# A change to a kernel

A Trainium2 kernel in raw Bass. Each change is traced through the code before it is run; then its result is given, and at the end why.

## The inputs

From the reference program:

~~~python
D_MODEL = 1024
BATCH = 1
SEQ = 512
DEPTH = 2
CHUNK = 64
N_META = 16
N_EVEN = (DEPTH + 1) // 2
N_ODD = DEPTH // 2
EPS = 1e-6
D_FF = 4 * D_MODEL
HG_HEADS = 4
HG_K = 128
HG_V = (D_MODEL // 2) // HG_HEADS
HG_KW = HG_HEADS * HG_K
HG_VW = HG_HEADS * HG_V
MLA_HEADS = 4
NOPE = 128
ROPE = 64
V_DIM = (D_MODEL // 2) // MLA_HEADS
QK_DIM = NOPE + ROPE
Q_RANK = 256
KV_RANK = 256
ROPE_THETA = 10000.0
Q_BLOCK = 128
IN_SPLITS = (HG_KW, 2 * HG_KW, 2 * HG_KW + HG_VW, 2 * HG_KW + 2 * HG_VW,
             2 * HG_KW + 2 * HG_VW + Q_RANK, 2 * HG_KW + 2 * HG_VW + Q_RANK + KV_RANK)
IN_COLS = 2 * HG_KW + 2 * HG_VW + Q_RANK + KV_RANK + ROPE
POOL_WINDOWS = (2, 4, 8, 16)
POOL_GROUPS = len(POOL_WINDOWS)
POOL_G = D_MODEL // POOL_GROUPS
DEPTH_2 = 1
N_MEM = 256
N_MIXERS = 3
MIXER_W = D_MODEL
GDN_DK = 128
GDN_DV = 128
GDN_HEADS = MIXER_W // GDN_DV
GDN_KW = GDN_HEADS * GDN_DK
GDN_VW = GDN_HEADS * GDN_DV
GDN_QKV = 2 * GDN_KW + GDN_VW
CONV_K = 4
ML_DQK = 64
def setup_inputs(seed=0):
    out = dict(first_inputs(seed))
    for name, value in second_inputs(seed + 1).items():
        if name != "x":
            out[name + "_2"] = value
    return out
def setup_inputs(seed=0):
    import zlib
    import numpy as np
    out = dict(_drawn_inputs(seed))
    spreads = {}
    factors = {'mlp_norm': 2.962,
     'hgrn_out_norm': 21.592,
     'mla_q_a_norm': 8.0,
     'mla_kv_a_norm': 8.0,
     'q_norm': 8.0,
     'k_norm': 8.0,
     'mem_norm_2': 26.268,
     'norm_pre_mix_2': 2.854,
     'norm_post_mix_2': 27.687,
     'norm_pre_ffn_2': 17.197,
     'norm_post_ffn_2': 37.112,
     'gdn_out_norm_2': 54.472,
     'pool_scale': 3.38}
    for name, (base, spread) in spreads.items():
        noise = np.random.default_rng([zlib.crc32(name.encode()), seed]).standard_normal(out[name].shape)
        drawn = base * np.exp(spread * noise) if base else spread * noise
        out[name] = __import__('jax').numpy.asarray(drawn.astype(out[name].dtype))
    for name, factor in factors.items():
        out[name] = (out[name] * factor).astype(out[name].dtype)
    return out
~~~

## The kernel

This version passes the check below. Parts that the changes do not touch are left out, as marked.

~~~python
import math
from contextlib import ExitStack
import concourse.bass as bass
import numpy as np
from concourse import mybir
F32 = mybir.dt.float32
LNEXP = "natural_log_exp_and_others"
FR = mybir.dt.float32r
U32 = mybir.dt.uint32
ALU = mybir.AluOpType
ACT = mybir.ActivationFunctionType
AXX = mybir.AxisListType.X
P = 128
D = 1024
KT = D // P
META = 16
SEQ = 512
L = META + SEQ
# ... lines 19 to 22 left out
NOPE, ROPE, RANK = 128, 64, 256
QK = NOPE + ROPE
# ... lines 25 to 27 left out
LEVELS = 7
MT = 4 * META
UNITS = HEADS * NCH
NMEM = 256
# ... lines 32 to 34 left out
FREE = 1
# ... lines 36 to 38 left out
VEC = {}
# ... lines 40 to 43 left out
    VEC[_n] = _at
    _at += _w
NVEC = _at
# ... lines 47 to 55 left out
BLOCK0, TILE0 = {}, {}
# ... lines 57 to 72 left out
ADDS = [7, 7, 6, 7, 6, 6, 0, 6]
SUMS = [1, 1, 1, 1, 1, 1, KT, 1]
# ... lines 75 to 82 left out
def build(nc, xT, memT, W, vecs_d, masks_d, rope_d, gates_d, out):
    ctx = ExitStack()
    with ctx:
# ... lines 86 to 108 left out
        H = place("H", [P, KT, L], F32)
# ... lines 110 to 113 left out
        R = [place(f"R{c}", [P, L], F32) for c in range(2)]
        SQ = [place(f"SQ{c}", [P, L], F32) for c in range(2)]
        R2 = place("R2", [P, L], F32)
        L2R = [R[1], R2]
        vecs = place("vecs", [P, NVEC], F32)
        masks = place("masks", [P, LEVELS + 5, P], F32)
        zero = place("zero", [P, 1], F32)
        eps = place("eps", [P, 1], F32)
# ... lines 122 to 125 left out
        ones = masks[:, LEVELS + 2, :]
# ... lines 127 to 159 left out
        RL, SB, TD = [RL0, RL1], [SB0, SB1], [SB0, SB1]
# ... lines 161 to 181 left out
        def total(m):
            return total_a if m < 5 else total_b
# ... lines 184 to 208 left out
        FH, FL, FO, GA0, GA1, GS0, GS1, GC0, GC1 = region(
            S0, ("FH", [P, 11, L], FR), ("FL", [P, 11, L], FR), ("FO", [P, KT, L], F32), ("GA0", [P, L], F32),
            ("GA1", [P, L], F32), ("GS0", [P, L], F32), ("GS1", [P, L], F32), ("GC0", [P, L], F32), ("GC1", [P, L], F32))
        GA, GS, GC = [GA0, GA1], [GS0, GS1], [GC0, GC1]
        ps = ctx.enter_context(nc.psum_tensor("ps", [P, 8, 512], F32))
# ... lines 214 to 218 left out
        tile_done = sem("tile_done")
        evac = [sem(f"evac{c}") for c in range(2)]
        consts_in, vecs_in, rope_in = sem("consts_in"), sem("vecs_in"), sem("rope_in")
        x_in = [sem(f"x_in{c}") for c in range(4)]
        zero_set = sem("zero_set")
        h_final, sq_done, sq_added = sem("h_final"), sem("sq_done"), sem("sq_added")
        sq_summed, r_ready = sem("sq_summed"), sem("r_ready")
        uh_done, u_done, r2_done = sem("uh_done"), sem("u_done"), sem("r2_done")
        relu2_done, hh_done, hid_done = sem("relu2_done"), sem("hh_done"), sem("hid_done")
        out_done = sem("out_done")
        passed = sem("passed")
        X = {n: sem("hg_" + n) for n in ("silu", "f", "d", "k", "lt", "lth", "ltl", "D", "E", "dk", "eb", "EQ", "A", "am", "vt",
                                         "vtc", "kd", "qb", "kt", "ktc", "st", "S", "o", "osq", "on", "or", "og", "oh",
                                         "end")}
        MX = {n: sem("meta_" + n) for n in ("pe", "act", "dve")}
        M = {n: sem("mla_" + n) for n in ("qa", "ksq", "kx", "kturn", "ks", "rope", "sq", "sum", "cn", "chi", "r", "c", "q", "qsum",
                                          "rr", "x", "turn", "s", "sc", "max", "exp", "p", "t", "tc", "pv", "o", "oh",
                                          "end")}
        N = {n: sem(n) for n in ("mem_sq", "mem_sum", "mem_r", "mem_hi", "mem_lo", "mem_vt", "mem_vtc", "dd",
                                 "conv", "conv_silu", "ab", "ab_row", "ab_in", "ab_hi", "ab_lo", "ab_x", "ab_ln", "ab_g", "ab_exp",
                                 "l2_sq", "l2_sum", "l2_r", "l2_done", "ma_s", "ma_o",
                                 "ma_end", "om_hi", "om_lo", "y_t", "f_silu", "f_hh",
                                 "f_hid", "y_out")}
        G = {n: sem("gd_" + n) for n in ("clear", "gb", "dec", "kk", "w", "inv", "vt", "vtc", "kt", "kg", "kq", "pt",
                                         "base", "a", "ac", "p", "up", "ks", "r", "qs", "qc", "y", "yc", "kv", "st",
# ... lines 244 to 248 left out
            v = (ap if len(ap.shape) == 2 else ap).rearrange("p (b s m) -> p b s m", s=2, m=m)
            return v[:, :, 0, :], v[:, :, 1, :]
        def evacuated(t):
            return evac[t % 2], t // 2 + 1 + FREE
        from_one = [N["conv_silu"]] + evac
        block = ctx.enter_context(nc.Block())
        @block.sync
        def _(sp):
            sp.dma_start(H[:, 0:2, :], xT[:, 0:2, :]).then_inc(x_in[0], 16)
            sp.dma_start(vecs[:, :], vecs_d).then_inc(vecs_in, 16)
# ... lines 259 to 267 stand in the diff
                sp.wait_ge(*ready)
                sp.dma_start(raw[s % NB][:, :, :], W[s]).then_inc(raw_in[s % NB], 16)
            def refills(first, last):
                with sp.Fori(first // NB, last // NB) as i:
                    for c in range(NB):
                        sp.wait_ge(w_lo, NB * i + c - NB + 1)
                        sp.dma_start(raw[c][:, :, :], W[bass.ds(NB * i + c, 1), :, :, :].rearrange("a p s e -> p (a s) e")
                                     ).then_inc(raw_in[c], 16)
            gin, end = BLOCK0["gin"] // SLOT + NB, BLOCK0["wout2"] // SLOT + NB
            refills(NB, gin // NB * NB)
            for s in range(gin // NB * NB, gin):
                refill(s, w_lo, s - NB + 1)
            sp.wait_ge(h_final, 16)
            sp.dma_start(spill, H[:, :, META:L]).then_inc(x_in[0], 16)
            for s in range(gin, end):
                refill(s, tile_done, TILE0["gin"] + s - gin + 1)
            sp.wait_ge(G["o"], 8)
            sp.dma_start(H[:, :, META:L], spill).then_inc(x_in[1], 16)
            full = -(-end // NB) * NB
# ... lines 287 to 296 stand in the diff
            pool.memset(eps[:, :], EPS).then_inc(zero_set, 1)
            pool.wait_ge(zero_set, 2)
            pool.wait_ge(N["ab_in"], 16)
            pool.tensor_tensor(ABH[:, :, :], ABW[:, :, :], zero[:, 0:1].rearrange("p (a b) -> p a b", a=1
                               ).to_broadcast([P, KT, 16]), ALU.add).then_inc(N["ab_hi"], 1)
            pool.wait_ge(N["ab_hi"], 1)
            pool.tensor_tensor(ABL[:, :, :], ABW[:, :, :], ABH[:, :, :].bitcast(F32), ALU.subtract
                               ).then_inc(N["ab_lo"], 1)
            for y in range(2 * HEADS):
                pool.wait_ge(M["q"], y + 1)
                a = SQ[y % 2][0:ROPE, :]
                pool.tensor_tensor(a, a, (SR[y % 2] if y < HEADS else KSQ)[:, :], ALU.add).then_inc(M["qa"], 1)
            pool.wait_ge(N["conv"], 24)
            pool.wait_ge(N["conv_silu"], 24 + FREE)
# ... lines 311 to 313 left out
            pool.wait_ge(tile_done, TILE0["wout2"])
# ... lines 315 to 319 left out
            for e in range(KT):
                pool.wait_ge(N["y_t"], e + 1)
                he = H[:, e, META:L]
                pool.tensor_tensor(he, he, GT[e % 2][:, META:L], ALU.add).then_inc(h_final, 1)
        @block.tensor
        def _(pe):
            class Stream:
                pos, tile, slots, tiles = 0, 0, 0, 0
            st = Stream()
            def take():
                s, b = st.pos // SLOT, st.pos % SLOT
                if b == 0:
                    pe.wait_ge(w_lo, s + 1 + st.slots)
                st.pos += 1
                gin = BLOCK0["gin"] <= st.pos - 1 < BLOCK0["wout2"]
                return whi[s % NB][:, b, :], (rlo if gin else wlo)[s % NB][:, b, :]
            def passes(dst, wh, wl, xh, xl, start, stop_):
                for n, (a, b) in enumerate(((wh, xh), (wh, xl), (wl, xh))):
                    mm = pe.matmul(dst, a, b, start=start and n == 0, stop=stop_ and n == 2)
                return mm
            def loop(n, blocks, tiles, body):
                assert blocks % (NB * SLOT) == 0 and tiles % 2 == 0
                pos, tile = st.pos, st.tile
# ... lines 343 to 348 left out
            def tile(ks, n, xh, xl, m=P, before=None, mid=None):
                t = st.tile
                pe.wait_ge(evac[t % 2], t // 2 + FREE + st.tiles // 2)
                dst = psum(t, n, m)
                for k in range(ks):
                    if before:
                        before(k)
                    wh, wl = take()
                    if n == L:
                        a, b = tok(xh(k), n), tok(xl(k), n)
                        for h in range(2):
                            mm = passes(dst[:, h, :], wh[:, 0:m], wl[:, 0:m], a[:, h, :], b[:, h, :], k == 0,
                                        k == ks - 1)
                    else:
                        mm = passes(dst, wh[:, 0:m], wl[:, 0:m], tok(xh(k), n), tok(xl(k), n), k == 0, k == ks - 1)
                    if mid and k == ks // 2 - 1:
                        mid()
                mm.then_inc(tile_done, 1)
                st.tile += 1
            def split_input(m):
                return lambda k: pe.wait_ge(u_done, 8 * (m - (m > 5)) + k + 1)
            def norm_sum(m):
                def ones_product(x, start, stop):
                    if m >= 3:
                        return pe.matmul(ps[:, 4, :], ones, x[:, META:L], start=start, stop=stop)
                    for h in range(2):
                        mm = pe.matmul(ps[:, 4 + h, 0:HALF], ones, x[:, h * HALF:(h + 1) * HALF], start=start, stop=stop)
                    return mm
                pe.wait_ge(sq_added, sum(ADDS[:m + 1]))
                mm = ones_product(total(m), True, ADDS[m] == KT - 1)
                if ADDS[m] < KT - 1:
                    pe.wait_ge(sq_done, KT * (m + 1))
                    mm = ones_product(SQ[1], False, True)
                mm.then_inc(sq_summed, 1)
            def norm_part(m, k):
                pe.wait_ge(sq_done, KT * m + k + 1)
                pe.matmul(ps[:, 4, :], ones, SQ[k % 2][:, META:L], start=k == 0, stop=k == KT - 1
                          ).then_inc(sq_summed, 1)
            def u(k):
                return UH[:, k, :]
            def ul(k):
                return UL[:, k, :]
            def mlp(m, n, layer):
                def quarter(q, first=False):
                    for j in range(8):
                        tile(KT, n, u, ul, before=split_input(m - 1) if j == 0 else None)
                    for e in range(8):
# ... lines 396 to 398 left out
                        tile(8, n, lambda f: HH[:, f, :], lambda f: HL[:, f, :], before=hid_wait)
# ... lines 400 to 416 left out
            def hgrn_decays(h, half):
                pe.wait_ge(X["ltl"], h + 1)
                if half:
                    pe.wait_ge(X["E"], LEVELS * h + 4)
                elif h:
                    pe.wait_ge(X["E"], LEVELS * h)
# ... lines 423 to 426 left out
                mm.then_inc(X["D"], 1)
            def hgrn_sums(h):
# ... lines 429 to 432 left out
                mm.then_inc(X["D"], 1)
            def hgrn_scores(h, l):
# ... lines 435 to 437 left out
                else:
                    pe.wait_ge(X["EQ"], LEVELS * h + l)
# ... lines 440 to 459 left out
            def hgrn_states(h):
# ... lines 461 to 463 left out
                mm.then_inc(X["st"], 1)
# ... lines 465 to 477 left out
            def hgrn_norm(h):
                pe.wait_ge(X["osq"], h + 1)
                pe.wait_ge(X["S"], h + 1)
                pe.matmul(ps[:, 6, :], ones, ZH[:, 12 + h, META:L], start=True, stop=True).then_inc(X["on"], 1)
# ... lines 482 to 509 left out
            def meta_norm():
                pe.wait_ge(MX["act"], 5)
                pe.matmul(ps[:, 7, MT:2 * MT], ones, MSQR[:, :], start=True, stop=True).then_inc(MX["pe"], 1)
            def hgrn():
# ... lines 514 to 517 left out
                for h in range(HEADS):
# ... lines 519 to 551 left out
                        hgrn_keys_turned(0)
                    else:
                        hgrn_states(h)
                    if h + 1 < HEADS:
                        hgrn_decays(h + 1, 0)
                    if h == 0:
                        meta_outputs()
                    hgrn_scores(h, 7)
                    if h == 0:
# ... lines 561 to 571 stand in the diff
                if k % 2 == 0:
                    wh, wl = take()
                c = ROPE * (k % 2)
                for h in range(2):
                    mm = passes(psum(t, L, ROPE)[:, h, :], wh[:, c:c + ROPE], wl[:, c:c + ROPE],
                                tok(u(k), L)[:, h, :], tok(ul(k), L)[:, h, :], k == 0, k == KT - 1)
            mm.then_inc(tile_done, 1)
            st.tile += 1
            def z_tile(x, mid=None):
                assert st.tile == FT["z%d" % x]
                tile(KT, L, u, ul, mid=mid)
            def csum(x):
                pe.wait_ge(M["sq"], x + 1)
                for g in range(2):
                    mm = pe.matmul(ps[:, 4 + 2 * (x // 2) + g, 0:HALF], ones, SQ[x % 2][:, g * HALF:(g + 1) * HALF],
                                   start=x % 2 == 0, stop=x % 2 == 1)
                mm.then_inc(M["sum"], 1)
# ... lines 589 to 603 left out
            for h in range(HEADS):
                tile(2, L, lambda k: CHI[:, k, :], lambda k: CLO[:, k, :])
                t = st.tile
                pe.wait_ge(evac[t % 2], t // 2 + FREE)
                wh, wl = take()
# ... lines 609 to 613 left out
                mm.then_inc(tile_done, 1)
# ... lines 615 to 648 left out
            for c in range(NCH):
                t, (q0, n, _) = st.tile, span(c)
                pe.wait_ge(evac[t % 2], t // 2 + FREE)
# ... lines 652 to 655 left out
                mm.then_inc(tile_done, 1)
# ... lines 657 to 747 left out
            pe.wait_ge(*evacuated(TILE0["memkv"] + 6))
            pe.wait_ge(*evacuated(TILE0["memkv"] + 7))
# ... lines 750 to 767 left out
            def gate_sums():
                pe.wait_ge(N["ab_g"], 1)
                pe.matmul(ps[:, 7, 128:160], upper, AB[:, 0, :], start=True, stop=True)
                pe.matmul(ps[:, 7, 160:192], ones, AB[:, 0, :], start=True, stop=True).then_inc(N["ab"], 1)
# ... lines 772 to 781 left out
            def head_norm(y, bank):
# ... lines 783 to 793 left out
                pe.matmul(ps[:, bank, :], ones, SQ[y % 2][:, META:L], start=True, stop=True).then_inc(N["l2_sum"], 1)
# ... lines 795 to 817 left out
            def values_turned(j):
                c, g = j // 2, j % 2
                if j == 0:
                    pe.wait_ge(N["conv_silu"], 24 + FREE)
# ... lines 822 to 824 left out
            def between(j):
                def hook(k):
                    if (j, k) == (1, 0):
                        gate_sums()
                    if (j, k) == (9, 4):
                        head_norm(0, 4)
                        head_norm(1, 5)
                    if (j, k) == (10, 2):
                        head_norm(2, 6)
                        head_norm(3, 7)
                    if (j, k) == (12, 0):
                        decay(0)
                        decay(1)
                    if (j, k) == (12, 6):
                        decay(2)
                        decay(3)
                    if (j, k) == (15, 2):
                        head_norm(4, 4)
                        head_norm(5, 5)
                    if (j, k) == (16, 0):
                        head_norm(6, 6)
                        head_norm(7, 7)
                    if (j, k) == (18, 0):
                        decay(4)
                        decay(5)
                    if (j, k) == (18, 6):
                        decay(6)
                        decay(7)
                    if (j, k) == (19, 4):
                        keys(0)
                        keys(1)
                    if (j, k) == (20, 2):
                        keys(2)
                        keys(3)
                    if (j, k) == (21, 2):
                        keys(4)
                        keys(5)
                    if (j, k) == (22, 2):
                        keys(6)
                        keys(7)
                    if 25 <= j < 29 and k == 0:
                        head_norm(8 + 2 * (j - 25), 4)
                        head_norm(9 + 2 * (j - 25), 5)
                    if 28 <= j and k == 4:
                        values_turned(j - 28)
                return hook
# ... lines 871 to 962 left out
            def state_keys(c, g):
                pe.wait_ge(G["st"], 2 * (c - 1) + g + 1)
# ... lines 965 to 1029 left out
                        pe.wait_ge(G["lo"], 8)
                return hook
            for e in range(KT):
                tile(12, SEQ, lambda k: OMH[:, k, :] if k < HEADS else YH[:, k - HEADS, :],
                     lambda k: OML[:, k, :] if k < HEADS else YL[:, k - HEADS, :], before=mixed(e))
            norm_sum(5)
            def first_input(k):
                norm_part(6, k)
                split_input(6)(k)
# ... lines 1039 to 1050 stand in the diff
                if ready:
                    act.wait_ge(*ready)
                if ADDS[m]:
                    if k >= 3:
                        act.wait_ge(sq_added, sum(ADDS[:m]) + k - 2)
                elif k >= 2:
                    act.wait_ge(sq_summed, sum(SUMS[:m]) + k - 1)
                dst = SQ[k % 2] if k or not ADDS[m] else total(m)
                c = META if m >= 3 else 0
                act.activation(dst[:, c:L], src[:, c:L], ACT.Square).then_inc(sq_done, 1)
            def rstd(m, n=D):
                act.wait_ge(sq_summed, sum(SUMS[:m + 1]))
                r = R[m % 2]
                if m >= 3:
                    r = r[:, META:L]
                    act.activation(r, ps[:, 4, :], ACT.Ln, bias=eps[:, 0:1], scale=1.0 / n)
                else:
                    r = r[:, :]
                    act.activation(tok(r, L), ps[:, 4:6, 0:HALF], ACT.Ln, bias=eps[:, 0:1], scale=1.0 / n)
                act.drain()
                act.activation(r, r, ACT.Exp, scale=-0.5).then_inc(r_ready, 1)
            def hi(m, k, vec):
                g = vecs[:, VEC[vec] + k:VEC[vec] + k + 1]
                c = META if m >= 3 else 0
                act.activation(UH[:, k, c:L], H[:, k, c:L], ACT.Copy, scale=g).then_inc(uh_done, 1)
            class Head:
                slot = 0
            def weights_hi(t, tiles=0, slots=0, to=None):
                to = to or min(END_OF[t] // SLOT + NB, NSLOTS)
                while Head.slot < to:
                    s = Head.slot
                    act.wait_ge(raw_in[s % NB], slots * (16 // NB) + 16 * (s // NB + 1))
                    if s >= NB:
                        act.wait_ge(tile_done, last_tile(s - NB) + 1 + tiles)
                    act.activation(whi[s % NB][:, :, :], raw[s % NB][:, :, :], ACT.Copy).then_inc(w_hi, 1)
                    Head.slot += 1
            act.preload_act_table_set(LNEXP)
            act.wait_ge(vecs_in, 16)
            act.wait_ge(zero_set, 2)
            for k in range(KT):
                if k % 2 == 0:
                    act.wait_ge(x_in[k // 2], 16)
                hi(0, k, "mix0")
# ... lines 1094 to 1102 stand in the diff
            def c_square(x):
                if x >= 2:
                    act.wait_ge(M["sum"], x - 1)
                act.wait_ge(*evacuated(FT["c%d" % x]))
                act.activation(SQ[x % 2][:, :], CZ[:, x, :], ACT.Square).then_inc(M["sq"], 1)
            def c_rstd(x):
                r = (R2, R[1])[x]
                act.wait_ge(M["sum"], 2 * x + 2)
                act.activation(tok(r[:, :], L), ps[:, 4 + 2 * x:6 + 2 * x, 0:HALF], ACT.Ln, bias=eps[:, 0:1],
                               scale=1.0 / RANK)
                act.drain()
                act.activation(r[:, :], r[:, :], ACT.Exp, scale=-0.5).then_inc(M["r"], 1)
            def c_hi(x):
                act.wait_ge(M["cn"], x + 1)
                act.activation(CHI[:, x, :], CZ[:, x, :], ACT.Copy).then_inc(M["chi"], 1)
# ... lines 1118 to 1125 left out
            act.activation(KSQ[:, :], KR[:, :], ACT.Square).then_inc(M["ksq"], 1)
# ... lines 1127 to 1134 left out
            def head_square(y):
                if y >= 2:
                    act.wait_ge(M["qsum"], y - 1)
                if y < HEADS:
                    act.wait_ge(*evacuated(FT["qn%d" % y]))
                    act.wait_ge(*evacuated(FT["qr%d" % y]))
                    act.activation(SR[y % 2][:, :], QR[:, y, :], ACT.Square)
# ... lines 1142 to 1144 left out
                act.activation(SQ[y % 2][:, :], a, ACT.Square).then_inc(M["q"], 1)
            def head_rstd(y):
# ... lines 1147 to 1153 left out
                act.activation(a, a, ACT.Exp, scale=-0.5).then_inc(M["rr"], 1)
                if y + 2 < 2 * HEADS:
                    head_square(y + 2)
            def values_out(c):
                t, n = FT["vt%d" % c], META if c == 0 else P
                act.wait_ge(tile_done, t + 1)
                act.activation(VT[0:n, c, :], psum(t, SEQ, n), ACT.Copy).then_inc(evac[t % 2], 1)
# ... lines 1161 to 1181 left out
            def exps(x):
# ... lines 1183 to 1187 left out
                act.activation(PP[x % 2][0:n, 0:nk], flat[0:n, 2048:2048 + nk], ACT.Exp, bias=stat[0:n, j:j + 1],
                               scale=QK ** -0.5, accum_out=stat[0:n, 8 + j:9 + j]).then_inc(M["exp"], 1)
# ... lines 1190 to 1200 left out
            def output(x):
# ... lines 1202 to 1204 left out
                act.activation(QN[:, h, q0:q0 + n], flat[:, 3584:3584 + n], ACT.Copy).then_inc(M["o"], 1)
            def hgrn_log(h):
# ... lines 1207 to 1214 left out
                act.activation(T1[:, :], T1[:, :], ACT.Ln, bias=1.0).then_inc(X["f"], 1)
            def hgrn_key(h):
                act.wait_ge(X["d"], h + 1)
                act.activation(ZH[:, 8 + h, :], ZH[:, 8 + h, :], ACT.Exp).then_inc(X["k"], 1)
            exps(0)
            for x in range(HEADS * NCH):
# ... lines 1221 to 1233 left out
                if x == 5:
                    act.drain()
                    g = VEC["hg_out"]
                    act.activation(ZH[:, 4:8, :], ZH[:, 4:8, :], ACT.Copy, scale=vecs[:, g:g + 1]).then_inc(X["silu"], 1)
# ... lines 1238 to 1241 left out
                if x == 16:
                    act.dma_start(MR[:, :, :], masks_d[:, LEVELS + 5:LEVELS + 15, :]).then_inc(x_in[2], 16)
# ... lines 1244 to 1246 left out
            def hgrn_log_hi(h):
                act.wait_ge(X["lt"], h + 1)
                act.activation(LTH[h % 2][:, :, :].rearrange("p c v -> p (c v)"), ps[:, 7, :], ACT.Copy).then_inc(X["lth"], 1)
            def hgrn_exp(h, l):
                act.wait_ge(X["D"], 3 * h + (1 if l <= 4 else 2))
# ... lines 1252 to 1256 left out
            def hgrn_exp_keys(h):
                act.wait_ge(X["D"], 3 * h + 2)
                act.activation(ED[:, :].rearrange("p (c t) -> p c t", c=4), ps[:, 0:4, 3 * P:4 * P], ACT.Exp
                               ).then_inc(X["dk"], 1)
            def hgrn_exp_sums(h):
                act.wait_ge(X["D"], 3 * h + 3)
                act.activation(GL[:, 0:4], ps[:, 6, P - 1:4 * P:P], ACT.Exp)
                act.activation(QB[h % 2][:, :], ps[:, 6, :], ACT.Exp).then_inc(X["eb"], 1)
            def hgrn_values_out(h):
                act.wait_ge(X["vt"], h + 1)
                act.activation(VTT[h % 2][:, :, :].rearrange("p c v -> p (c v)"), ps[:, 6, :], ACT.Copy).then_inc(X["vtc"], 1)
            def hgrn_keys_out(h):
                act.wait_ge(X["kt"], h + 1)
                act.activation(KDT[:, :, :].rearrange("p c v -> p (c v)"), ps[:, 6, 0:3 * P], ACT.Copy).then_inc(X["ktc"], 1)
            def hgrn_square(h):
                act.wait_ge(X["o"], h + 1)
                act.activation(ZH[:, 12 + h, META:L], ps[:, 7, :], ACT.Square).then_inc(X["osq"], 1)
            def hgrn_rstd(h):
# ... lines 1275 to 1278 left out
                act.activation(a, a, ACT.Exp, scale=-0.5).then_inc(X["or"], 1)
            def hgrn_hi(h):
                act.wait_ge(X["og"], h + 1)
                act.activation(UH[:, h, META:L], ZH[:, 12 + h, META:L], ACT.Copy).then_inc(X["oh"], 1)
            def mla_hi(h):
                act.activation(UH[:, 4 + h, :], QN[:, h, :], ACT.Copy).then_inc(M["oh"], 1)
# ... lines 1285 to 1289 left out
            act.activation(LMH[:, :], ps[0:MT, 6, 0:P], ACT.Copy).then_inc(MX["act"], 1)
# ... lines 1291 to 1294 left out
            act.activation(XM[:, :, :].rearrange("p l t -> p (l t)"), ps[:, 6, 0:5 * MT], ACT.Exp).then_inc(MX["act"], 1)
# ... lines 1296 to 1299 left out
            for h in range(HEADS):
                hgrn_exp_keys(h)
                if h == 1:
# ... lines 1303 to 1305 left out
                    act.activation(MSQR[:, :], MSQR[:, :], ACT.Exp, scale=-0.5).then_inc(MX["act"], 1)
# ... lines 1307 to 1312 left out
                else:
                    meta_done(4)
                    act.activation(KDTZ[:, :, :].rearrange("p h k -> p (h k)"), ps[0:MT, 6, :], ACT.Copy).then_inc(MX["act"], 1)
# ... lines 1316 to 1323 left out
                else:
                    meta_done(5)
                    act.activation(SM[:, :, :].rearrange("p h k -> p (h k)"), ps[:, 6, :], ACT.Copy).then_inc(MX["act"], 1)
# ... lines 1327 to 1335 left out
                if h == 0:
                    meta_done(6)
                    act.activation(MSQR[:, :], ps[:, 7, 0:MT], ACT.Square).then_inc(MX["act"], 1)
# ... lines 1339 to 1345 left out
            for t in (6, 7):
                act.wait_ge(*evacuated(TILE0["wout"] + t))
            for e in range(KT):
                hi(1, e, "mlp0")
            def mlp(layer, n, m):
                odd = TILE0["mlp%d" % layer] % 2
                b = TILE0["mlp%d" % layer]
                def quarter(i, last, first=False):
                    q, base = i + FQ * layer, i * 16 + b
                    for j in range(8):
                        act.wait_ge(tile_done, base + j + 1)
# ... lines 1357 to 1359 left out
                        act.activation(r, psum(odd + j, n), ACT.Relu).then_inc(evac[(odd + j) % 2], 1)
                        act.wait_ge(evac[(odd + j) % 2], i * 8 + (b + j) // 2 + 1 + FREE)
                        act.activation(tok(HH[:, j, :], n), r, ACT.Square).then_inc(hh_done, 1)
# ... lines 1363 to 1408 left out
            act.activation(VMT[:, :, :], ps[:, 6:8, :], ACT.Copy).then_inc(N["mem_vtc"], 1)
# ... lines 1410 to 1416 left out
            act.activation(AB[:, 3:5, :], AB[:, 3:5, :], ACT.Ln, bias=1.0).then_inc(N["ab_ln"], 1)
# ... lines 1418 to 1422 left out
            def head_square(y):
# ... lines 1424 to 1428 left out
                act.activation(SQ[y % 2][:, META:L], QKV[:, x, :], ACT.Square).then_inc(N["l2_sq"], 1)
            def head_rstd(y, bank, to):
# ... lines 1431 to 1434 left out
                act.activation(a, a, ACT.Exp, scale=-0.5).then_inc(N["l2_r"], 1)
# ... lines 1436 to 1443 left out
            def decay(j):
# ... lines 1445 to 1447 left out
                for x in range(4):
                    n = 4 * j + x
                    last = act.activation(PTD[:, n, :], ps[:, 6 + j % 2, x * P:(x + 1) * P], ACT.Exp,
                                          bias=SCAL[:, 3, n:n + 1])
# ... lines 1452 to 1459 left out
            act.activation(SCAL[:, 5, :], ps[:, 7, 160:192], ACT.Exp).then_inc(N["ab_exp"], 1)
# ... lines 1461 to 1511 left out
            def exps(h):
# ... lines 1513 to 1515 left out
                for c in range(4):
                    last = act.activation(am_p[h % 2][:, c, :],
                                          ps[:, 2 * (h % 2) + c // 2, NMEM * (c % 2):NMEM * (c % 2 + 1)], ACT.Exp,
                                          bias=am_s[h % 2][:, c:c + 1], scale=P ** -0.5,
                                          accum_out=am_s[h % 2][:, 4 + c:5 + c])
                last.then_inc(M["exp"], 1)
            def shares_out(h):
                act.wait_ge(M["t"], UNITS + h + 1)
                act.activation(am_t[:, :, :], ps[:, 6:8, :], ACT.Copy).then_inc(M["tc"], 1)
            def memory_out(h):
                act.wait_ge(N["ma_o"], h + 1)
                act.activation(ZQ[:, 8 + h, :], ps[:, 4, :], ACT.Copy).then_inc(N["ma_end"], 1)
            def keys_out(j, bank):
                c, g = j // 2, j % 2
                act.wait_ge(G["kt"], j + 1)
                for x in range(4):
                    n = 4 * j + x
                    last = act.activation(KG[c][:, 4 * g + x, :], ps[:, bank, x * P:(x + 1) * P], ACT.Copy,
                                          scale=SCAL[:, 4, n:n + 1])
# ... lines 1535 to 1550 left out
            def memory_hi(h):
                act.activation(OMH[:, h, :], ZQ[:, 8 + h, :], ACT.Copy).then_inc(N["om_hi"], 1)
            def corner32(c):
# ... lines 1554 to 1557 left out
                act.activation(A32[p][96:P, :, 64:96], ps[96:P, b, :].rearrange("p (h t) -> p h t", h=GH)[:, :, 32:64],
                               ACT.Copy).then_inc(G["ac"], 1)
# ... lines 1560 to 1592 left out
            def queries_out(c, g):
                act.wait_ge(G["qs"], 2 * (c - 1) + g + 1)
                act.wait_ge(G["on"], 2 * (c - 1) + g + 1)
                for x in range(4):
                    n = 8 * c + 4 * g + x
                    last = act.activation(QS[g][:, x, :], ps[:, 5 + 2 * g, x * P:(x + 1) * P], ACT.Copy,
                                          scale=SCAL[:, 2, n:n + 1])
                last.then_inc(G["qc"], 1)
            def solved(c, g):
                act.wait_ge(G["y"], 2 * c + g + 1)
                act.activation(YT[g][:, :, :], by_head(4 + 2 * g), ACT.Copy).then_inc(G["yc"], 1)
            def rstd_heads(c, g):
# ... lines 1605 to 1611 left out
                act.activation(a, a, ACT.Exp, scale=-0.5).then_inc(G["nr"], 1)
            def gated_hi(c, g):
                act.wait_ge(G["gt"], 2 * c + g + 1)
                act.activation(YH[:, 4 * g:4 * g + 4, c * P:(c + 1) * P], YG[g][:, :, :], ACT.Copy).then_inc(G["hi"], 1)
# ... lines 1616 to 1639 left out
            for e in range(KT):
                t = TILE0["wout2"] + e
                act.wait_ge(tile_done, t + 1)
                act.activation(tok(Y[:, e, :], SEQ), psum(t, SEQ), ACT.Copy).then_inc(evac[t % 2], 1)
                weights_hi(t)
                act.drain()
                square(5, e, Y[:, e, :])
            rstd(5)
            for e in range(KT):
                square(6, e, H[:, e, :], (h_final, 16 + e + 1))
                hi(6, e, "pre_ffn")
            rstd(6)
            act.preload_act_table(ACT.Silu)
            def f_hi(a, j):
                act.wait_ge(*evacuated(TILE0["ffn"] + 30 * a + 2 * j + 1))
                act.activation(FH[:, j, META:L], GC[j % 2][:, META:L], ACT.Copy).then_inc(N["f_hh"], 1)
            for a in range(2):
                for j in range(11):
                    act.wait_ge(*evacuated(TILE0["ffn"] + 30 * a + 2 * j))
                    act.activation(GS[j % 2][:, META:L], GA[j % 2][:, META:L], ACT.Silu).then_inc(N["f_silu"], 1)
                    weights_hi(TILE0["ffn"] + 30 * a + 2 * j)
                    if j:
                        f_hi(a, j - 1)
                    weights_hi(TILE0["ffn"] + 30 * a + 2 * j + 1)
# ... lines 1664 to 1673 stand in the diff
                dve.sem_inc(first, FREE)
            def lo(m, k, vec):
                g = vecs[:, VEC[vec] + k:VEC[vec] + k + 1]
                dve.wait_ge(uh_done, 8 * (m - (m > 5)) + k + 1)
                c = META if m >= 3 else 0
                dve.scalar_tensor_tensor(UL[:, k, c:L], H[:, k, c:L], g, UH[:, k, c:L].bitcast(F32), ALU.mult,
                                         ALU.subtract).then_inc(u_done, 1)
            def added(m, k):
                if k:
                    dve.wait_ge(sq_done, KT * m + k + 1)
                    c = META if m >= 3 else 0
                    dve.drain()
                    dve.tensor_tensor(total(m)[:, c:L], total(m)[:, c:L], SQ[k % 2][:, c:L], ALU.add
                                      ).then_inc(sq_added, 1)
            def scaled(t, n, dst, r, extra=0, m=P):
                dve.wait_ge(tile_done, t + 1 + extra)
                dve.tensor_tensor(dst, psum(t, n, m), tok(r[0:m, :], n), ALU.mult).then_inc(evac[t % 2], 1)
# ... lines 1691 to 1696 left out
                    dve.wait_ge(w_hi, s + 1 + slots)
                    gin = isinstance(slots, int) and BLOCK0["gin"] <= (s + slots) * SLOT < BLOCK0["wout2"]
                    dve.tensor_tensor((rlo if gin else wlo)[s % NB][:, :, :], raw[s % NB][:, :, :], whi[s % NB][:, :, :].bitcast(F32),
                                      ALU.subtract).then_inc(w_lo, 1)
                    Rest.slot += 1
            dve.wait_ge(vecs_in, 16)
            for k in range(KT):
                if k % 2 == 0:
                    dve.wait_ge(x_in[k // 2], 16)
# ... lines 1706 to 1714 stand in the diff
            def gain(n, x=0):
                return vecs[:, VEC[n] + x:VEC[n] + x + 1]
            def z_out(x):
                t = FT["z%d" % x]
                scaled(t, L, tok(ZH[:, x, :], L), R[0])
                weights_lo(t)
            def c_norm(x):
                dve.scalar_tensor_tensor(CZ[:, x, :], CZ[:, x, :], gain("cq", x), (R2 if x < 2 else R[1])[:, :], ALU.mult,
                                         ALU.mult).then_inc(M["cn"], 1)
# ... lines 1724 to 1727 left out
            for x in range(4):
                scaled(FT["c%d" % x], L, tok(CZ[:, x, :], L), R[0])
                weights_lo(FT["c%d" % x])
            scaled(FT["kr"], L, tok(KR[:, :], L), R[0], m=ROPE)
# ... lines 1732 to 1759 left out
            def plain(name, dst, m=P):
                t = FT[name]
                dve.wait_ge(tile_done, t + 1)
                dve.tensor_copy(tok(dst, L), psum(t, L, m)).then_inc(evac[t % 2], 1)
# ... lines 1764 to 1839 left out
            def hgrn_weigh(h, l):
                m = CH >> l
                dve.wait_ge(X["E"], LEVELS * h + l)
# ... lines 1843 to 1858 left out
            def hgrn_state(h):
                dve.wait_ge(X["st"], h + 1)
# ... lines 1861 to 1983 left out
            def mlp(layer, n, m, split):
# ... lines 1985 to 1990 left out
                def quarter(i, last, early=False):
# ... lines 1992 to 2005 left out
                    for e in range(8):
                        dve.wait_ge(tile_done, base + 8 + e + 1)
                        a, he = tok(TD[e % 2][:, :], n), tok(H[:, e, :], n)
# ... lines 2009 to 2066 left out
            for e in range(KT):
                t, g = TILE0["pool"] + e, VEC["pool"] + e
                dve.wait_ge(tile_done, t + 1)
                he = tok(H[:, e, :], SEQ)
# ... lines 2071 to 2114 left out
            for j in range(24):
                t, c = TILE0["gin"] + j, GIN_ORDER[j]
                dve.wait_ge(tile_done, t + 1)
                xp, ca = XP[j % 2], CA[j % 2]
                dve.tensor_tensor(xp[:, 3:3 + SEQ], psum(t, SEQ), R[0][:, META:L], ALU.mult).then_inc(evac[t % 2], 1)
                gin_lo(j)
                dve.drain()
                if j >= 2:
                    dve.wait_ge(N["conv_silu"], j - 1 + FREE)
# ... lines 2124 to 2132 left out
                if j == 1:
# ... lines 2134 to 2138 left out
                    dve.tensor_tensor(SCAL[:, 4, :], ps[:, 7, 160:192], SCAL[:, 3, :], ALU.add).then_inc(N["ab_x"], 1)
# ... lines 2140 to 2167 left out
            for x in range(12):
                t = TILE0["gin"] + 24 + x
                dve.wait_ge(tile_done, t + 1)
                dve.tensor_tensor(ZQ[:, x, :], psum(t, SEQ), R[0][:, META:L], ALU.mult).then_inc(evac[t % 2], 1)
# ... lines 2172 to 2261 left out
            def state(c, g):
# ... lines 2263 to 2270 left out
                last.then_inc(G["st"], 1)
            def output(c, g):
                dve.wait_ge(G["o"], 2 * c + g + 1)
                a = QS[g][:, :, :]
                if c:
                    dve.tensor_tensor(a, a, by_head(5 + 2 * g), ALU.add).then_inc(G["oo"], 1)
# ... lines 2277 to 2325 left out
            for e in range(KT):
                weights_lo(TILE0["wout2"] + e)
                if e:
                    added(5, e - 1)
            dve.wait_ge(r_ready, 6)
            for e in range(KT):
                g = VEC["post_mix"] + e
                if e >= 2:
                    dve.wait_ge(h_final, 16 + e - 1)
                dve.scalar_tensor_tensor(GT[e % 2][:, META:L], Y[:, e, META:L], vecs[:, g:g + 1], R[1][:, META:L],
# ... lines 2336 to 2340 left out
            dve.wait_ge(r_ready, 7)
            def f_lo(a, j):
                dve.wait_ge(N["f_hh"], 11 * a + j + 1)
                dve.tensor_tensor(FL[:, j, META:L], GC[j % 2][:, META:L], FH[:, j, META:L].bitcast(F32), ALU.subtract
                                  ).then_inc(N["f_hid"], 1)
            for a in range(2):
                b = TILE0["ffn"] + 30 * a
                for j in range(11):
                    if j >= 2:
                        dve.wait_ge(N["f_silu"], 11 * a + j - 1)
                    dve.wait_ge(tile_done, b + 2 * j + 1)
                    dve.tensor_tensor(GA[j % 2][:, META:L], psum(b, SEQ), R[0][:, META:L], ALU.mult
                                      ).then_inc(evac[b % 2], 1)
                    weights_lo(b + 2 * j)
                    if j:
                        f_lo(a, j - 1)
                    dve.wait_ge(tile_done, b + 2 * j + 2)
                    dve.wait_ge(N["f_silu"], 11 * a + j + 1)
                    dve.drain()
                    dve.tensor_tensor(GC[j % 2][:, META:L], psum(b + 1, SEQ), GS[j % 2][:, META:L], ALU.mult
# ... lines 2361 to 2367 stand in the diff
                        dve.tensor_tensor(FO[:, e, META:L], psum(t, SEQ), R[0][:, META:L], ALU.mult
                                          ).then_inc(evac[t % 2], 1)
                        weights_lo(t)
                    else:
                        x = GA[e % 2][:, META:L]
                        dve.drain()
                        dve.tensor_tensor(x, psum(t, SEQ), R[0][:, META:L], ALU.mult).then_inc(evac[t % 2], 1)
                        weights_lo(t)
                        dve.drain()
# ... lines 2377 to 2390 stand in the diff
    masks = []
    for l in range(1, LEVELS + 1):
        m = CH >> l
        masks.append((s // (2 * m) == t // (2 * m)) & (s % (2 * m) < m) & (t % (2 * m) >= m))
    half = ROPE // 2
    turn = np.where(t == s - half, -1.0, 0.0) * (s < ROPE) + np.where(t == s + half, 1.0, 0.0) * (t < ROPE)
    early = np.where((s == 0) & (t >= 64), BIG, 0.0)
    masks += [s == t, s <= t, s >= 0, turn + early, np.where(s > t, BIG, 0.0)]
    for l in range(1, LEVELS + 1):
        m = CH >> l
        block, right = s // m == t // m, t % (2 * m) >= m
        masks.append(block & np.where(right, s <= t, s > t))
    masks += [s > t, s <= t, (s // META == t // META) & (s > t)]
    return np.ascontiguousarray(np.stack([np.broadcast_to(x, (P, P)) for x in masks], 1).astype(np.float32))
# ... lines 2405 to 2410 left out
def pack(i):
    blocks = []
    def put(w, cols, kt=None):
        w = np.asarray(w)
        for c in cols:
            for k in range(w.shape[0] // P) if kt is None else kt:
                b = np.zeros((P, P), np.float32)
                part = w[k * P:(k + 1) * P, c:c + P]
                b[:, 0:part.shape[1]] = part
# ... lines 2420 to 2508 left out
~~~

## The check

Each version is built for the chip and then run in the instruction-level simulator with its race detector on. The run must end, and the outputs must be finite and agree with the reference within bounds. A version can fail by a data race, a semaphore race, a deadlock, NaN or inf, wrong values, a read of memory that it has not written, or a refusal by the build. The simulator fills memory that was never written with NaN and refuses most reads of bytes that still belong to an earlier tile.

## Change 1, to the kernel above

~~~diff
--- before.py
+++ after.py
@@ -259,9 +259,10 @@
             sp.dma_start(raw[0][:, :, :], W[0]).then_inc(raw_in[0], 16)
             for c in range(1, 4):
                 sp.dma_start(H[:, 2 * c:2 * c + 2, :], xT[:, 2 * c:2 * c + 2, :]).then_inc(x_in[c], 16)
-            sp.dma_start(masks[:, :, :], masks_d[:, 0:LEVELS + 5, :]).then_inc(consts_in, 16)
             for c in range(1, NB):
                 sp.dma_start(raw[c][:, :, :], W[c]).then_inc(raw_in[c], 16)
+                if c == 1:
+                    sp.dma_start(masks[:, :, :], masks_d[:, 0:LEVELS + 5, :]).then_inc(consts_in, 16)
             sp.dma_start(TAB[:, :, :], rope_d).then_inc(rope_in, 16)
             sp.dma_start(ABW[:, :, :], gates_d).then_inc(N["ab_in"], 16)
             def refill(s, *ready):
@@ -287,10 +288,12 @@
             for s in range(end, full):
                 refill(s, w_lo, s - NB + 1)
             refills(full, NSLOTS)
-            for k in range(KT):
-                sp.wait_ge(N["y_out"], k + 1)
-                sp.dma_start(out[:, k, :], H[:, k, META:L]).then_inc(out_done, 16)
-            sp.wait_ge(out_done, 16 * KT)
+            for x in range(2):
+                for y, (e, n) in enumerate(((0, 4), (4, 2), (6, 2))):
+                    sp.wait_ge(N["y_out"], 3 * x + y + 1)
+                    sp.dma_start(out[:, e:e + n, x * NMEM:(x + 1) * NMEM],
+                                 H[:, e:e + n, META + x * NMEM:META + (x + 1) * NMEM]).then_inc(out_done, 16)
+            sp.wait_ge(out_done, 16 * 6)
         @block.gpsimd
         def _(pool):
             pool.memset(zero[:, :], 0.0).then_inc(zero_set, 1)
@@ -561,11 +564,11 @@
                         hgrn_states(0)
                 hgrn_outputs(HEADS - 1)
                 hgrn_norm(HEADS - 1)
-            pe.wait_ge(consts_in, 16)
+            def first_norm():
+                pe.wait_ge(consts_in, 16)
+                norm_sum(0)
             for x in range(4):
-                tile(KT, L, u, ul, before=split_input(0) if x == 0 else None)
-                if x == 0:
-                    norm_sum(0)
+                tile(KT, L, u, ul, before=split_input(0) if x == 0 else None, mid=first_norm if x == 1 else None)
             t = st.tile
             pe.wait_ge(evac[t % 2], t // 2 + FREE)
             for k in range(KT):
@@ -1039,12 +1042,31 @@
             for a in range(2):
                 for j in range(22):
                     tile(KT, SEQ, u, ul, before=first_input if a == j == 0 else None)
-                for e in range(KT):
+                for e in range(KT if a == 0 else KT - 2):
                     def hid_wait(f):
                         if e == 0:
                             pe.wait_ge(N["f_hid"], 11 * a + f + 1)
                     tile(11, SEQ, lambda f: FH[:, f, :], lambda f: FL[:, f, :], before=hid_wait)
-            norm_sum(7)
+            def last_norm(x):
+                c = META + x * NMEM
+                pe.wait_ge(sq_added, sum(ADDS) + x)
+                pe.matmul(ps[:, 4 + x, 0:NMEM], ones, total(7)[:, c:c + NMEM], start=True, stop=False)
+                pe.wait_ge(sq_done, KT * 8 - 2 + 2 * x + 2)
+                pe.matmul(ps[:, 4 + x, 0:NMEM], ones, SQ[1][:, c:c + NMEM], start=False, stop=True).then_inc(sq_summed, 1)
+            pos, t = st.pos, st.tile
+            for x in range(2):
+                st.pos = pos
+                for e in range(2):
+                    pe.wait_ge(evac[(t + e) % 2], (t + e) // 2 + FREE)
+                    c = META + x * NMEM
+                    for f in range(11):
+                        wh, wl = take()
+                        mm = passes(ps[:, 2 * ((t + e) % 2) + x, 0:NMEM], wh, wl, FH[:, f, c:c + NMEM], FL[:, f, c:c + NMEM],
+                                    f == 0, f == 10)
+                        if x == 1 and e == 0 and f == 5:
+                            last_norm(0)
+                    mm.then_inc(tile_done, 1)
+            last_norm(1)
         @block.scalar
         def _(act):
             def square(m, k, src, ready=None):
@@ -1094,9 +1116,8 @@
                 if k == 1:
                     weights_hi(0, to=1)
             square(0, 0, H[:, 0, :])
-            square(0, 1, H[:, 1, :])
             weights_hi(0, to=2)
-            for k in range(2, KT):
+            for k in range(1, KT):
                 square(0, k, H[:, k, :])
             weights_hi(0, to=NB)
             rstd(0)
@@ -1664,10 +1685,24 @@
                 f_hi(a, 10)
                 for e in range(KT):
                     weights_hi(TILE0["ffn"] + 30 * a + 22 + e)
-                    if a:
+                    if a and e < KT - 2:
                         square(7, e, FO[:, e, :], (h_final, 24 + e + 1))
+                        act.drain()
+                        act.activation(FO[:, e, META:L], FO[:, e, META:L], ACT.Copy,
+                                       scale=vecs[:, VEC["post_ffn"] + e:VEC["post_ffn"] + e + 1]).then_inc(N["f_hh"], 1)
             act.preload_act_table_set(LNEXP)
-            rstd(7)
+            for x in range(2):
+                c = META + x * NMEM
+                r = R[1][:, c:c + NMEM]
+                for e in range(KT - 2, KT):
+                    act.wait_ge(h_final, 24 + KT - 2 + 2 * x + e - KT + 2 + 1)
+                    if x == 0:
+                        act.wait_ge(sq_added, sum(ADDS[:7]) + e - 2)
+                    act.activation(SQ[e % 2][:, c:c + NMEM], FO[:, e, c:c + NMEM], ACT.Square).then_inc(sq_done, 1)
+                act.wait_ge(sq_summed, sum(SUMS[:7]) + x + 1)
+                act.activation(r, ps[:, 4 + x, 0:NMEM], ACT.Ln, bias=eps[:, 0:1], scale=1.0 / D)
+                act.drain()
+                act.activation(r, r, ACT.Exp, scale=-0.5).then_inc(r_ready, 1)
         @block.vector
         def _(dve):
             for first in from_one:
@@ -1706,9 +1741,8 @@
                 lo(0, k, "mix0")
                 if k == 1:
                     weights_lo(0, to=1)
-            added(0, 1)
             weights_lo(0, to=2)
-            for k in range(2, KT):
+            for k in range(1, KT):
                 added(0, k)
             weights_lo(0, to=NB)
             dve.wait_ge(r_ready, 1)
@@ -2361,7 +2395,7 @@
                                       ).then_inc(evac[(b + 1) % 2], 1)
                     weights_lo(b + 2 * j + 1)
                 f_lo(a, 10)
-                for e in range(KT):
+                for e in range(KT if a == 0 else KT - 2):
                     t = b + 22 + e
                     dve.wait_ge(tile_done, t + 1)
                     if a == 0:
@@ -2377,14 +2411,54 @@
                         dve.tensor_tensor(FO[:, e, META:L], FO[:, e, META:L], x, ALU.add).then_inc(h_final, 1)
                         if e:
                             added(7, e - 1)
-            dve.wait_ge(r_ready, 8)
-            for e in range(KT):
-                g = VEC["post_ffn"] + e
-                x, he = GA[e % 2][:, META:L], H[:, e, META:L]
+            t = TILE0["ffn"] + 58
+            def part(x):
+                return slice(META + x * NMEM, META + (x + 1) * NMEM)
+            def evict_half(x, e):
+                a = GA[e][:, part(x)]
+                dve.wait_ge(tile_done, t + 2 * x + e + 1)
                 dve.drain()
-                dve.scalar_tensor_tensor(x, FO[:, e, META:L], vecs[:, g:g + 1], R[1][:, META:L], ALU.mult, ALU.mult)
+                dve.tensor_tensor(a, ps[:, 2 * ((t + e) % 2) + x, 0:NMEM], R[0][:, part(x)], ALU.mult)
                 dve.drain()
-                dve.tensor_tensor(he, he, x, ALU.add).then_inc(N["y_out"], 1)
+                o = FO[:, KT - 2 + e, part(x)]
+                dve.tensor_tensor(o, o, a, ALU.add).then_inc(h_final, 1)
+            def add_half(x):
+                dve.wait_ge(sq_done, KT * 7 + KT - 2 + 2 * x + 1)
+                a = total(7)[:, part(x)]
+                dve.drain()
+                dve.tensor_tensor(a, a, SQ[0][:, part(x)], ALU.add).then_inc(sq_added, 1)
+            def scale_tiles(x, e, n):
+                o = FO[:, e:e + n, part(x)]
+                dve.tensor_tensor(o, o, R[1][:, part(x)].rearrange("p (a t) -> p a t", a=1).to_broadcast([P, n, NMEM]), ALU.mult)
+            def scale_tile(x, e):
+                o, g = FO[:, e, part(x)], VEC["post_ffn"] + e
+                dve.scalar_tensor_tensor(o, o, vecs[:, g:g + 1], R[1][:, part(x)], ALU.mult, ALU.mult)
+            def add_tiles(x, e, n):
+                h = H[:, e:e + n, part(x)]
+                dve.tensor_tensor(h, h, FO[:, e:e + n, part(x)], ALU.add).then_inc(N["y_out"], 1)
+            def finish(x, between=None):
+                dve.wait_ge(r_ready, 8 + x)
+                dve.wait_ge(N["f_hh"], 22 + KT - 2)
+                scale_tiles(x, 0, 4)
+                scale_tiles(x, 4, 2)
+                if between:
+                    between()
+                scale_tile(x, 6)
+                scale_tile(x, 7)
+                dve.drain()
+                add_tiles(x, 0, 4)
+                add_tiles(x, 4, 2)
+                add_tiles(x, 6, 2)
+            evict_half(0, 0)
+            added(7, 5)
+            evict_half(0, 1)
+            add_half(0)
+            def sixth():
+                evict_half(1, 0)
+                add_half(1)
+            finish(0, sixth)
+            evict_half(1, 1)
+            finish(1)
 def constants():
     s = np.arange(P)[:, None]
     t = np.arange(P)[None, :]
~~~

### Trace

1. Hunks in order.
   - SP start: the `masks` DMA moves behind `raw[1]`.
   - SP end: six output DMAs of half the tokens (`y_out`, `out_done`).
   - PE start: `norm_sum(0)` moves from after tile 0 into the middle of tile 1 (banks 4, 5).
   - PE end: FFN tiles 58 and 59 are split into two 256-column passes with `st.pos` rewound. `last_norm` uses banks 4 and 5.
   - ACT and DVE start: `square(0,1)` and `added(0,1)` move behind `weights_*(0, to=2)`.
   - ACT end: in-place prescale of `FO` tiles 0 to 5 (`f_hh`), then per-half squares and rstd.
   - DVE end: the loop is cut to six tiles, then half evictions, half sums and finishes on `GA`, `FO`, `total(7)`, `H`.

2. Start, SP. `consts_in` still gets 16 once, and no DMA before it waits on anything. PE keeps `pe.wait_ge(consts_in, 16)` directly before its first read of `ones`.

3. Start, can PE stall? Tile 1 takes its first block in slot 1 (one slot per 8-block tile, as `TILE0["gin"] + s - gin + 1` implies SLOT = 8), so it needs `w_lo` >= 2. ACT and DVE now both convert slot 1 before squares 1 to 7, so that wait does not need the norm. Tile 1 needs `evac[1]` >= FREE, preset by DVE. At k = 3 `first_norm` waits for `sq_added` 7 and then `sq_done` 8. Square k >= 3 waits `sq_added` >= k-2, and DVE adds k = 1 on `sq_done` 2. The chain moves. Tile 2 needs the eviction of tile 0, which needs `r_ready` 1, after the norm is issued. No cycle exists.

4. Start, PSUM. `psum(t, L)` uses two banks per parity. The norm's `start=True` falls in banks 4 and 5, so the open group of tile 1 keeps its written bits; the Trainium skill's PSUM page limits the clear to the bank of the output.

5. Weight rewind. Are the 22 last blocks still resident on the second pass? NB divides 16 (`16 // NB`) and ACT's start uses to=1, 2, NB. NB = 4 fits those; its line is left out. With total 8K, the blocks 8K-22 to 8K-1 lie in slots K-3, K-2, K-1, inside four. Only slots K and above could overwrite them.

6. Could padding slots exist? ACT still calls `weights_hi` for e = 6, 7, and a padded slot K+1 would overwrite slot K-3 after `tile_done` of x=0, e=0. Counting blocks from the shapes: first input 32+4+128, MLA 12+16, wout 64, two MLPs 1024, pool 16, memkv 64, gin 36*8 = 288, wout2 96, ffn 528. The sum is 2272 = 284*8, and 284 is a multiple of 4. The count therefore fills the ring without padding, though `NSLOTS` is not printed.

7. DVE drops `weights_lo` of tiles 58 and 59. Is a slot left unconverted? At tile 57, `END_OF` = 8K-22, giving (8K-22)//8 + 3 = K, which is NSLOTS. Every slot is converted by `weights_lo(t)` at e = 5. ACT's matching calls for e = 6, 7 do nothing. The first block of the split starts at offset 2 of slot K-3, so `take` does not wait there; tile 57 used that slot at offsets 0 and 1 and waited for it.

8. Split tiles, banks. t is ffn+58 on PE (30+22+6) and on DVE. `evac[(t+e)%2]` >= (t+e)//2+FREE covers tiles 56 and 57, evicted at e = 4, 5. Pass x writes bank 2*((t+e)%2)+x, so pass 1 writes banks DVE is not reading in pass 0. `evict_half(x, e)` waits `tile_done` t+2x+e+1, the exact order of PE's increments. No bank is written twice, so missing `evac` increments leave nothing waiting. PE completes matmuls in order.

9. `h_final`: 24 before, 30 after six tiles, then 31, 32, 33, 34. ACT waits 24+6+2x+(e-6)+1: 31, 32, 33, 34. These match.

10. `sq_added`: sum(ADDS[:7]) = 39. Loop trips e = 1..5 call `added` for k = 0..4, four increments, 43. `added(7,5)` gives 44, `add_half(0)` 45, `add_half(1)` 46. `last_norm(x)` waits 45+x. ACT's half squares wait 43 before overwriting `SQ[0]` (k = 4 consumed) and 44 before `SQ[1]` (k = 5 consumed). For x = 1 the other columns were released by the same waits.

11. `sq_done`: 56+6 = 62, then 63, 64, 65, 66. `add_half` waits 63+2x, `last_norm` 64+2x. `added(7,5)` waits 62. `sq_summed` waits 14+x+1, with one increment per `last_norm`. `r_ready` becomes 8, then 9. All agree.

12. Does the interleaving deadlock? PE halts in x=1, e=0 after f=5 for 45 and 64. Those need only `tile_done` t+2, already given, and ACT's x=0 squares. ACT then makes `r_ready` 8. DVE enters `finish(0)` and `sixth` waits t+3, which PE reaches after `last_norm(0)`. `add_half(1)` needs `sq_done` 65, which needs `h_final` 33 from the line before. `evict_half(1,1)` gives 34, ACT gives 66, PE sums, `r_ready` is 9. The chain ends.

13. Norm banks. `last_norm(0)` starts bank 4, last read by ACT in `rstd(6)`, which precedes the squares PE waits for. `last_norm(1)` uses bank 5, not the bank 4 that ACT reads for x = 0. `add_half(1)` changes `total(7)` only in columns 272 to 527, while `last_norm(0)` reads 16 to 271.

14. Prescale. ACT squares `FO[e]`, drains, then scales in place with post_ffn and raises `f_hh`: 22+6 = 28. DVE waits `N["f_hh"], 22 + KT - 2` = 28 before `scale_tiles`. The latest `f_lo` wait is 22, on the same ACT queue order, so the extra increments cannot satisfy it early. Tiles 6 and 7 are not prescaled and get g in `scale_tile`. Each tile receives its gain once.

15. DVE hazards on its own queue. The skill's VectorE page says a read after a write on the same engine is not safe by itself. `evict_half` drains before writing `GA` and before adding; `add_half` drains; `finish` drains between scaling and `add_tiles`. `scale_tile(0, 6)` reads `FO` written before `sixth`'s drains. In `finish(1)`, tile 7's sum came from `evict_half(1,1)` without a following drain; four instructions on, `scale_tile(1,7)` reads it. Does anything order it? ACT waited `h_final` 34 from that write, and DVE waited `r_ready` 9 from ACT: the completion is observed.

16. Operands. `R[1]` broadcast over n tiles is a step-0 middle dimension on SBUF, the form already used for `zero`. Only one PSUM input appears in `evict_half`. `R[1]` part 1 and part 0 are disjoint columns.

17. Output. `y_out` gets three increments per half in the order 0-3, 4-5, 6-7; SP waits 3x+y+1 and stores the same tiles and columns. DVE's later writes touch other tiles or the other half. `out_done` 96 = 6*16 covers every DMA, and both halves cover 512 tokens.

18. Weighing. No count, bank or value disagrees. The riskiest access is the second read of the weight slots after `st.pos = pos`; the cap `min(END_OF[t] // SLOT + NB, NSLOTS)` closes it with the count in step 6, while the definitions of NB and NSLOTS are left out. The forecast is that the version passes.

Verdict before the run: it passes the check (chance of passing: 88 in 100).

### Result

The version passed the check. It also gave the right result on a Trainium2 chip.

## Why change 1 passed

A near version failed with a data race:

~~~text
RaceCondition: Single-core race (core 0)
WRITE(total_b_165) without proper synchronization with prior op READ(total_b_165) which is PE instruction #10355, but this WRITE is only synchronized with PE instructions through #10336.
Prior Instruction I-10970 :  PE Matmult wait:S[sq_added]>=44 out=[dt.float32@ps_set+2048:[[4096, 128], [1, 256]]] in=[dt.float32@total_b_165_set+16:[[528, 128], [1, 256]], dt.float32@masks_74_set+1152:[[1536, 128], [1, 128]]] start_tensor_calc=True stop_tensor_calc=False tile_size=(128, 128) tile_position=(0, 0) 
[cut]
~~~

From that version to this one:

~~~diff
--- before.py
+++ after.py
@@ -1050,5 +1050,5 @@
             def last_norm(x):
                 c = META + x * NMEM
-                pe.wait_ge(sq_added, sum(ADDS) - 1 + x)
+                pe.wait_ge(sq_added, sum(ADDS) + x)
                 pe.matmul(ps[:, 4 + x, 0:NMEM], ones, total(7)[:, c:c + NMEM], start=True, stop=False)
                 pe.wait_ge(sq_done, KT * 8 - 2 + 2 * x + 2)
~~~

The place most easily broken is the hand count in `last_norm`. Before the last block `sq_added` stands at `sum(ADDS[:7])` = 39. In the six-tile loop `added(7, e - 1)` increments for k = 1 to 4, giving 43. `added(7, 5)` gives 44, `add_half(0)` 45 and `add_half(1)` 46. `sum(ADDS)` is 45, so `pe.wait_ge(sq_added, sum(ADDS) + x)` waits for 45 and 46: each half of `total(7)` is read only after its own last addition.

The near version had `sum(ADDS) - 1 + x`. Its 44 is already met by `added(7, 5)`. The message shows that matmul: `wait:S[sq_added]>=44`, reading 256 columns of `total_b_165` from 16, into `ps` at element 2048, which is bank 4. The unordered WRITE is likely the `tensor_tensor` of `add_half(0)`, because the message does not print the writer. DVE's preceding wait, `sq_done` 63, comes from ACT and says nothing about this PE read. The same shift for x = 1 would let 45 release the read before `add_half(1)`; the printed message does not show that pair.

The deciding rule comes from the code and the message: where only that semaphore orders the reader, its threshold must be at least the count after the last write of the bytes read.

The trace in hindsight. Step 10 decided it: 43, 44, 45, 46 against a wait of 45+x, which recounts correctly and is exactly what the near version got wrong. Steps 11 and 12 add the matching `sq_done` 64 and the chain without a cycle. Step 3 has one false clause: `norm_sum(0)` does not wait for `sq_done` 8, because `ADDS[0]` is 7 = `KT - 1` and the branch `if ADDS[m] < KT - 1:` is not taken. It waits only for `sq_added` 7, so the conclusion that no cycle exists stands. Step 6 rests in part on left-out lines: the MLA blocks "12+16" and memkv 64 are not fully printed, and `NB` and `NSLOTS` are not printed; its sum of 2272 = 284*8 recounts. Steps 5 and 7 lean on those values. The simulator pass settles the doubt about resident weights for that check, and the separate chip run gave the right result. Step 18 named the weight rewind as the riskiest access rather than the threshold of step 10.

To carry over. When a final reduction is split into halves that share one counting semaphore, list every increment in issue order and check that each reader's threshold is at least the count after the last write of its own half.
